# A change to a kernel

A Trainium2 kernel in raw Bass. Each change is traced through the code before it is run; then its result is given, and at the end why.

## The inputs

From the reference program:

~~~python
D_MODEL = 1024
BATCH = 1
SEQ = 256
DEPTH = 2
CHUNK = 64
N_MIXERS = 2
N_LAYERS_A = (DEPTH + 1) // 2
N_LAYERS_B = DEPTH // 2
SGU_BLOCK = 128
SGU_WIDTH = 2 * D_MODEL
SGU_GROUPS = 16
SGU_GROUP_DIM = SGU_WIDTH // SGU_GROUPS
RWKV_HEAD_DIM = 64
RWKV_HEADS = D_MODEL // RWKV_HEAD_DIM
DECAY_LORA = 64
AAA_LORA = 64
MV_LORA = 32
GATE_LORA = 128
FFN_HIDDEN = 4 * D_MODEL
RMS_EPS = 1e-6
LN_EPS = 1e-5
GN_EPS = 64e-5
DEPTH_2 = 1
ATTN_HEADS = 8
HEAD_DIM = 64
ATTN_WIDTH = ATTN_HEADS * HEAD_DIM
Q_BLOCK = 128
POOL_WINDOWS = (2, 4, 8, 16)
POOL_GROUPS = len(POOL_WINDOWS)
POOL_WIDTH = D_MODEL - ATTN_WIDTH
POOL_GROUP_DIM = POOL_WIDTH // POOL_GROUPS
IN_WIDTH = 3 * ATTN_WIDTH + ATTN_HEADS + POOL_WIDTH
N_EXPERT_GROUPS = 4
EXPERTS_PER_GROUP = 8
TOP_K_EXPERT = 2
D_EXPERT = 256
N_MOD = 6
EPS = 1e-6
NEG_INF = -1e30
FGATE_BIAS_INIT = 3.0
_drawn_inputs = setup_inputs
def setup_inputs(seed=0):
    out = dict(first_inputs(seed))
    for name, value in second_inputs(seed + 1).items():
        if name != "x":
            out[name + "_2"] = value
    return out
def setup_inputs(seed=0):
    import zlib
    import numpy as np
    out = dict(_drawn_inputs(seed))
    spreads = {}
    factors = {'sgu_b_in': 4.034,
     'sgu_ln_g': 3.485,
     'sgu_ln_b': 6.029,
     'rwkv_w_lora_a': 8.0,
     'rwkv_w_lora_b': 8.0,
     'rwkv_a0': 3.892,
     'rwkv_k_k': 4.035,
     'rwkv_k_a': 3.482,
     'rwkv_ln_g': 4.721,
     'rwkv_ln_b': 7.67,
     'norm_mix_g_2': 8.0,
     'norm_ffn_g_2': 4.723,
     'norm_final_g_2': 8.534,
     'b_fgate_2': 37.508,
     'pool_scale_2': 2.828,
     'b_router_group_2': 8.0,
     'b_router_expert_2': 8.0}
    for name, (base, spread) in spreads.items():
        noise = np.random.default_rng([zlib.crc32(name.encode()), seed]).standard_normal(out[name].shape)
        drawn = base * np.exp(spread * noise) if base else spread * noise
        out[name] = __import__('jax').numpy.asarray(drawn.astype(out[name].dtype))
    for name, factor in factors.items():
        out[name] = (out[name] * factor).astype(out[name].dtype)
    return out
~~~

## The kernel

This version passes the check below. Parts that the changes do not touch are left out, as marked.

~~~python
from contextlib import ExitStack
import numpy as np
import concourse.bass as bass
from concourse import mybir
F32 = mybir.dt.float32
F32R = mybir.dt.float32r
ALU = mybir.AluOpType
ACT = mybir.ActivationFunctionType
AX = mybir.AxisListType
P = 128
SEQ, D = 256, 1024
TT = SEQ // P
KT = D // P
# ... lines 14 to 18 left out
NCH = SEQ // CH
AH = 8
AW = AH * HD
PG = 4
WINDOWS = (2, 4, 8, 16)
NORMS = [0, 1, 2, 3, 4, "f", 5, "g"]
NG, NE = 4, 8
EXPERTS = NG * NE
DE = 256
NMOD = 6
CAP = 32
# ... lines 30 to 35 stand in the diff
RING = 4
AHEAD = 3
SLOT = 2048
STAGES = [("sgu_v", 8), ("sgu_u", 8), ("sgu_out", 8), ("ffn0", 32), ("rwkv_k", 4), ("rwkv_r", 4),
          ("rwkv_v", 4), ("rwkv_o", 4), ("ffn1", 32), ("in2", 8), ("out2", 4)]
FIRST, PIECES = {}, 0
for _name, _count in STAGES:
    FIRST[_name] = PIECES
    PIECES += _count
COLS = [("norm_mix0", 8), ("norm_mix1", 8), ("norm_ffn0", 8), ("norm_ffn1", 8), ("b_in_u", 16),
        ("sgu_ln_g", 16), ("sgu_ln_b", 16), ("mu", 48), ("w0", 8), ("a0", 8), ("k_k", 8),
# ... lines 47 to 51 left out
CONSTS = [("ident", 128), ("ones", 128), ("strict_lower", 64), ("strict_upper", 64),
# ... lines 53 to 59 left out
def shape_constants():
# ... lines 61 to 63 left out
    put("ident", np.eye(P))
# ... lines 65 to 78 left out
    half = np.arange(P)[:, None] // HD
# ... lines 80 to 93 left out
def attention_constants():
# ... lines 95 to 100 left out
    for odd in range(2):
        base = ODD * odd
        rows[base + AH:base + 2 * AH, 0] = 1.0
        rows[base:base + AH, 1] = 1.0
        for j in range(AH // 2):
            h = 2 * j + odd
# ... lines 107 to 116 left out
def build(nc, a, out):
    with ExitStack() as ctx:
        sems = {}
        def sem(name):
            if name not in sems:
                sems[name] = ctx.enter_context(nc.semaphore(name))
            return sems[name]
# ... lines 124 to 133 left out
        X = sb("X", TT * D)
# ... lines 135 to 145 left out
        Xv = X[:, :].rearrange("p (t d) -> p t d", t=TT)
# ... lines 147 to 157 left out
        ident = cc("ident")
# ... lines 159 to 235 left out
        gates = slot(10).rearrange("p (m d) -> p m d", m=2)
# ... lines 237 to 260 left out
        moe_index = nc.alloc_sbuf_tensor_at("moe_index", [P, EXTRA + 1], mybir.dt.int32, offset=where[0])
        where[0] += 64
        assert where[0] <= nc.sbuf_usable_end, where[0]
        iota = small[:, 384:640]
        slots12 = scr[:, 0:4].rearrange("p (w t) -> p w t", w=2)
        wslot = scr[:, 128:132].rearrange("p (b n) -> p b n", b=2)
        G12 = slot(8)[:, 0:4 * OCT].rearrange("p (w t n) -> p w t n", w=2, t=TT)
        Gw = [slot(8)[:, (4 + 2 * b) * OCT:(6 + 2 * b) * OCT] for b in range(2)]
        token_weight = [arena[:, 11 * SLOT + 204 + 2 * w:11 * SLOT + 206 + 2 * w] for w in range(2)]
        Grs = [slot_r(f"Gr{b}", 9, TT * OCT, TT * OCT * b) for b in range(2)]
        GrT = [tiles(g[:, :], TT) for g in Grs]
        scatter = [slot_r(f"scatter{b}", 9, TT * OCT, TT * OCT * (b + 2)) for b in range(2)]
        picked = [tiles(slot(4 + b)) for b in range(2)]
        e_silu = slot(6)[:, 0:DE].rearrange("p (k f) -> p k f", k=2)
        e_hid = slot(6)[:, DE:2 * DE].rearrange("p (k f) -> p k f", k=2)
        e_hidT = slot(6)[:, 2 * DE:3 * DE].rearrange("p (k s) -> p k s", k=2)
# ... lines 277 to 285 left out
        w_e = [[sb(f"w_e{b}{j}", SLOT, at=ring_at + 4 * SLOT * (3 * b + j)) for j in range(3)] for b in range(4)]
        gate_ahead = [[w_e[0][0][:, :], slot(7)], [w_e[1][0][:, :], slot(1)]]
        Yh, Yl = slot_r("Yh", 0, D), slot_r("Yl", 0, D, D)
# ... lines 289 to 294 left out
        ps = ctx.enter_context(nc.psum_tensor("ps", [P, 8, 512], F32))
# ... lines 296 to 301 left out
        def part(b):
# ... lines 303 to 324 left out
        def _(sp):
# ... lines 326 to 332 left out
            sp.dma_start(ident, a["consts"][:, CST["ident"]:CST["ident"] + P]).then_inc(sem("ident_in"), 16)
# ... lines 334 to 399 left out
            def gate_part_ahead(b, step, v):
                sp.dma_start(gate_ahead[b][step % 2].rearrange("p (o n) -> p o n", o=1),
                             w_expert[0][:, bass.ds(v, 1), :]).then_inc(sem(f"w_ahead{step % 2}"), 16)
            def four_loads(step, v, after_next=None):
                sp.wait_ge(sem("expert_gate_mm"), step)
# ... lines 405 to 412 left out
                sp.wait_ge(sem("gate_up_mm"), step)
                for b in range(FOUR):
                    expert_part(1, b, v[b])
                sp.wait_ge(sem("down_mm"), 2 * step)
# ... lines 417 to 433 left out
            last = EXPERTS // FOUR - 1
# ... lines 435 to 437 left out
            sp.wait_ge(sem("moe_index"), 1)
            more = sp.value_load(moe_index[0:1, EXTRA:EXTRA + 1], min_val=0, max_val=EXTRA)
# ... lines 440 to 450 left out
        def _(pool):
            def lo(n, i=None):
                pool.wait_ge(hi_done, n + 1 if i is None else i * RING + (n + 1))
                pool.tensor_tensor(wlo[n % RING][:, :], raw[n % RING][:, :],
                                   whi[n % RING][:, :].bitcast(F32), ALU.subtract).then_inc(lo_done, 1)
# ... lines 456 to 484 left out
        def _(act):
            def hi(n, i=0, per=0):
# ... lines 487 to 496 left out
                act.activation(whi[n % RING][:, :], raw[n % RING][:, :], ACT.Copy).then_inc(hi_done, 1)
# ... lines 498 to 563 left out
            def ffn(layer, n):
# ... lines 565 to 591 left out
                if layer == 1:
# ... lines 593 to 596 left out
                    for odd in range(2):
                        act.activation(wf_part(0, odd), w_f, ACT.Copy).then_inc(sem("c_sigmoid"), 1)
# ... lines 599 to 602 left out
                act.activation(one_less[:, 0:24], mu[:, 24:48], ACT.Copy, scale=-1.0, bias=1.0).then_inc(sem("lora_mid"), 1)
# ... lines 604 to 615 left out
            def rwkv():
# ... lines 617 to 631 left out
                act.activation(r_mid[64:128, :], ps[64:128, 2, 0:SEQ], ACT.Copy).then_inc(sem("lora_mid"), 1)
# ... lines 633 to 652 left out
                def r_copies(c):
                    act.wait_ge(used, MIX + 4 + c + 1)
                    act.activation(r_r[:, 2 * c:2 * c + 2, :], ps[:, 4 + c, :].rearrange("p (f n) -> p f n", f=2),
                                   ACT.Copy).then_inc(sem("rwkv_copied"), 1)
# ... lines 657 to 706 left out
                for q in range(4):
                    act.activation(r_ktm[:, q // 2, by_heads(q), :], turned(4 + q).rearrange("p (h s) -> p h s", h=8),
                                   ACT.Copy).then_inc(sem("turned"), 1)
                for q in range(4):
                    act.activation(r_AU[:, q // 2, by_heads(q), 0, :], turned(8 + q).rearrange("p (h s) -> p h s", h=8),
                                   ACT.Copy).then_inc(sem("turned"), 1)
                for q in range(4):
                    act.activation(r_gT[:, 2 * q:2 * q + 2, :], turned(12 + q).rearrange("p (f n) -> p f n", f=2), ACT.Copy
# ... lines 715 to 720 left out
                for q in range(4):
                    act.activation(r_AU[:, q // 2, by_heads(q), 1, :], turned(20 + q).rearrange("p (h s) -> p h s", h=8),
                                   ACT.Copy).then_inc(sem("turned"), 1)
                for b in range(8):
                    t, q = b // 4, b % 4
                    act.wait_ge(sem("PS_mm"), b + 1)
                    act.activation(r_PS[:, t, 4 * q:4 * q + 4, :, :],
                                   ps[:, (b + 4) % 8, :].rearrange("p (h w s) -> p h w s", h=4, w=2), ACT.Copy
# ... lines 729 to 740 left out
                for q in range(4):
                    act.wait_ge(sem("y_gated"), q + 1)
                    act.activation(ChT[:, 2 * q:2 * q + 2, :], ps[:, 4 + q, :].rearrange("p (f n) -> p f n", f=2), ACT.Copy
# ... lines 744 to 747 left out
            def gates_and_mixer():
                act.wait_ge(sem("ada_used"), 27)
                act.dma_start(gates[:, 0, :], a["b_ada_2"][:, 2 * D:3 * D].to_broadcast([P, D])
                              ).then_inc(sem("gate_in"), 16)
                act.dma_start(gates[:, 1, :], a["b_ada_2"][:, 5 * D:6 * D].to_broadcast([P, D])
# ... lines 753 to 781 left out
                for c in range(4):
                    act.wait_ge(used, IN + c + 1)
                    act.activation((qT if c < 2 else kT)[:, 2 * (c % 2):2 * (c % 2) + 2, :],
                                   ps[:, 4 + c, :].rearrange("p (f n) -> p f n", f=2), ACT.Copy,
# ... lines 786 to 794 left out
                def exponentials(p):
                    for h in (2 * p, 2 * p + 1):
                        act.wait_ge(sem("att_max"), h + 1)
                        for t, at in ((0, slice(0, P)), (1, slice(P, 3 * P))):
# ... lines 799 to 802 left out
                def token_copies(dst, first):
                    for t in range(TT):
                        act.activation(dst[:, t, :], ps[:, first + t, :], ACT.Copy).then_inc(sem("in2_copied"), 1)
                def pool_high(g):
                    act.wait_ge(sem("pmix_mm"), g + 1)
                    act.activation(C2hT[:, 4 + g, :], ps[:, 6 + g % 2, SEQ:2 * SEQ], ACT.Copy, scale=colv("pool_scale", g)
# ... lines 809 to 826 left out
                for j in range(2):
                    act.wait_ge(sem("att_tp"), j + 1)
                    act.activation(C2h[:, 512 * j:512 * (j + 1)], ps[:, 6 + j, :], ACT.Copy).then_inc(sem("c2_hi"), 1)
            def moe():
                act.dma_start(iota, a["iota"]).then_inc(sem("iota_in"), 16)
# ... lines 832 to 834 left out
                for t in range(TT):
                    act.activation(XhT[:, t, :], x_normal[:, t, :], ACT.Copy).then_inc(sem("x_hi"), 1)
                act.dma_start(finrow, a["norm_final_g_2"].unsqueeze(0).to_broadcast([P, D])
                              ).then_inc(sem("fin_in"), 16)
                act.wait_ge(sem("ro_logits"), 1)
                act.activation(ro[:, 72:80], ro[:, 72:80], ACT.Exp).then_inc(sem("ro_exp"), 1)
                act.wait_ge(sem("ro_logits"), 2)
                act.activation(ro[:, 200:202], ro[:, 200:202], ACT.Exp).then_inc(sem("ro_exp"), 1)
                def copy_picked(buf, part, bank):
                    for f in range(2):
                        k = 2 * part + f
                        ins = act.activation(picked[buf][:, k, :], ps[:, bank, OCT * f:OCT * (f + 1)],
                                             ACT.Identity, scale=gain2[:, 8 + k:9 + k], bias=modcol[:, 24 + k:25 + k])
                    ins.then_inc(sem("picked"), 1)
# ... lines 849 to 876 stand in the diff
            ffn(1, FIRST["ffn1"])
            gates_and_mixer()
            moe()
        @block.vector
        def _(dve):
            chained = [0]
            chain = sem("dve_chain")
            def do(ins):
                chained[0] += 1
                ins.then_inc(chain, 1)
            def settle():
                dve.wait_ge(chain, chained[0])
            def scales(m):
                for t in range(TT):
# ... lines 891 to 896 left out
                    else:
                        dve.tensor_scalar(tiles(diag[:, :], TT)[:, t, :], ident, rstd[:, t:t + 1], None, ALU.mult
                                          ).then_inc(sem("norm_xn"), 1)
            def lows(m, gain):
                for j in range(KT):
                    dve.wait_ge(sem("norm_hi"), 4 * m + j // 2 + 1)
                    dve.scalar_tensor_tensor(HlT[:, j, :], ps[:, 4 + j // 2, 256 * (j % 2):256 * (j % 2 + 1)], gain(j),
                                             HhT[:, j, :].bitcast(F32), ALU.mult, ALU.subtract
                                             ).then_inc(sem("norm_h"), 1)
            def add_to_x(name, parts, last):
                before = ACC_BEFORE[name] + (21 if name in ("ffn0", "ffn1") else 0)
                for b in parts:
                    if b < 3:
                        dve.wait_ge(acc_done, before + b + 1)
                    else:
                        dve.wait_ge(used, last)
                    dve.tensor_tensor(part(b), ps[:, b, :], part(b), ALU.add).then_inc(x_part, 1)
# ... lines 914 to 918 left out
            dve.tensor_tensor(wlo[0][:, :], raw[0][:, :], whi[0][:, :].bitcast(F32), ALU.subtract).then_inc(lo_done, 1)
# ... lines 920 to 952 left out
            for t in range(TT):
                dve.tensor_scalar(v[:, t, :], v[:, t, :], bna[:, 2 * t:2 * t + 1], rstd[:, t:t + 1],
                                  ALU.subtract, ALU.mult).then_inc(sem("v_norm"), 1)
# ... lines 956 to 969 left out
            def gate_low(q):
                at = slice(512 * (q % 2), 512 * (q % 2) + 512)
                dve.wait_ge(sem("gate_hi"), q + 1)
                dve.tensor_tensor(Al[:, at], ps[:, 4 + q % 4, :], Ah[:, at].bitcast(F32), ALU.subtract
# ... lines 974 to 980 left out
            def ffn(layer):
# ... lines 982 to 984 left out
                def squared(i, j):
# ... lines 986 to 990 left out
                    dve.tensor_tensor(Fl[:, 512 * j:512 * (j + 1)], hidden, Fh[:, 512 * j:512 * (j + 1)].bitcast(F32),
                                      ALU.subtract).then_inc(sem("ffn_hid"), 1)
# ... lines 993 to 997 left out
                def low(n):
                    dve.wait_ge(hi_done, n + 1)
                    dve.tensor_tensor(wlo[n % RING][:, :], raw[n % RING][:, :], whi[n % RING][:, :].bitcast(F32), ALU.subtract
                                      ).then_inc(lo_vector, 1)
                def ada(r, j):
                    unit = 3 * r + j
                    at, k = unit // KT, unit % KT
                    section, buf = macc[:, SLOT * at:SLOT * (at + 1)], slot(8 + j)
                    dve.wait_ge(sem(f"ada_in{j}"), 16 * r + 16)
                    if k == 0:
                        ins = dve.tensor_scalar(section, buf, cact[:, k:k + 1], None, ALU.mult)
                    else:
                        dve.wait_ge(sem("ada_used"), unit + 3)
                        ins = dve.scalar_tensor_tensor(section, buf, cact[:, k:k + 1], section, ALU.mult, ALU.add)
# ... lines 1012 to 1025 left out
                if layer == 1:
# ... lines 1027 to 1034 left out
                    for odd in range(2):
                        dve.wait_ge(sem("c_sigmoid"), 2 + odd)
# ... lines 1037 to 1048 left out
            def rwkv():
# ... lines 1050 to 1087 left out
                dve.tensor_tensor(slot(5), slot(6), slot(5), ALU.subtract).then_inc(sem("cum_excl"), 1)
# ... lines 1089 to 1173 left out
                def beside(lv, i):
# ... lines 1175 to 1184 left out
                    if lv == 3:
# ... lines 1186 to 1188 left out
                        dve.tensor_tensor(v, v, per_eight(mean, i), ALU.subtract).then_inc(sem("v_parts"), 1)
# ... lines 1190 to 1239 left out
                for pair in ((0, 1), (2, 3)):
                    for b in pair:
                        dve.wait_ge(sem("y_sq"), b + 1)
                        dve.tensor_reduce(var[:, 8 * b:8 * (b + 1)], eight(r_sq, b), AX.X, ALU.add).then_inc(sem("gn_var"), 1)
# ... lines 1244 to 1259 left out
                def low(q):
                    dve.wait_ge(sem("y_hi"), q + 1)
                    dve.tensor_tensor(ClT[:, 2 * q:2 * q + 2, :], ps[:, 4 + q, :].rearrange("p (f n) -> p f n", f=2),
                                      ChT[:, 2 * q:2 * q + 2, :].bitcast(F32), ALU.subtract).then_inc(sem("rwkv_T"), 1)
# ... lines 1264 to 1288 left out
            def gated_add(before, last):
                tmp = tiles(slot(4), 4)
                for b in range(4):
                    if b < 3:
                        dve.wait_ge(acc_done, before + b + 1)
                    else:
                        dve.wait_ge(used, last)
# ... lines 1296 to 1298 left out
                    dve.tensor_tensor(part(b), part(b), tmp[:, b, :], ALU.add).then_inc(x_part, 1)
            def mixer2():
# ... lines 1301 to 1400 left out
                for j in range(2):
                    dve.wait_ge(sem("c2_hi"), 4 + j + 1)
                    dve.tensor_tensor(C2l[:, 512 * j:512 * (j + 1)], ps[:, 6 + j, :], C2h[:, 512 * j:512 * (j + 1)].bitcast(F32),
                                      ALU.subtract).then_inc(sem("c2_lo"), 1)
                settle()
                gated_add(ACC_BEFORE["out2"], PIECES)
            def moe():
# ... lines 1408 to 1416 left out
                prod = ro[:, 256:256 + TT * EXPERTS].rearrange("p (t g e) -> p t g e", t=TT, g=NG)
                comb = ro[:, 384:384 + TT * EXPERTS].rearrange("p (t g e) -> p t g e", t=TT, g=NG)
# ... lines 1419 to 1423 left out
                def first_max(dst, src, top_value, n):
                    desc = cc("descending", 8 - n, n).unsqueeze(1).to_broadcast([P, TT, n])
                    step(dst, src, spread(top_value, n), ALU.is_equal)
                    step(dst, dst, desc, ALU.mult)
                    do(dve.tensor_reduce(rank, dst, AX.X, ALU.max))
                    settle()
                    step(dst, dst, spread(rank, n), ALU.is_equal)
# ... lines 1431 to 1433 left out
                do(dve.tensor_reduce(gmax, lg, AX.X, ALU.max))
                settle()
                dve.tensor_tensor(gexp, lg, spread(gmax, NG), ALU.subtract).then_inc(sem("ro_logits"), 1)
                first_max(gone, lg, gmax, NG)
                step(prod, le, gone.unsqueeze(3).to_broadcast([P, TT, NG, NE]), ALU.mult)
                do(dve.tensor_reduce(sel, prod.rearrange("p t g e -> p t e g"), AX.X, ALU.add))
                settle()
                do(dve.tensor_reduce(m1, sel, AX.X, ALU.max))
# ... lines 1442 to 1445 left out
                do(dve.tensor_reduce(m2, work, AX.X, ALU.max))
                settle()
                dve.tensor_tensor(e2, m2, m1, ALU.subtract).then_inc(sem("ro_logits"), 1)
# ... lines 1449 to 1453 left out
                over, limit = ro[:, 576:800].rearrange("p (n e) -> p n e", e=EXPERTS), ro[:, 960:967]
                table = ro[:, 256:256 + EXTRA * EXPERTS].rearrange("p (o e) -> p o e", e=EXPERTS)
                index = ro[:, 968:968 + EXTRA]
# ... lines 1457 to 1463 left out
                do(dve.tensor_scalar(base, iota[:, 0:EXPERTS], float(CAP), None, ALU.mult))
                do(dve.tensor_scalar(limit, iota[:, 1:8], float(CAP), None, ALU.mult))
                for t in range(TT):
                    dve.wait_ge(sem("x_hi"), t + 1)
                    do(dve.tensor_tensor(XlT[:, t, :], x_normal[:, t, :], XhT[:, t, :].bitcast(F32), ALU.subtract))
# ... lines 1469 to 1473 left out
                do(dve.tensor_scalar(beyond, at_slot, float(CAP), None, ALU.is_gt))
                do(dve.tensor_tensor(over, count.unsqueeze(1).to_broadcast([P, 7, EXPERTS]),
                                     limit.unsqueeze(2).to_broadcast([P, 7, EXPERTS]), ALU.is_gt))
                settle()
                do(dve.tensor_reduce(extra, over.rearrange("p n e -> p e n"), AX.X, ALU.add))
                settle()
                do(dve.tensor_tensor_scan(upto, cc("ones", 0, EXPERTS), extra, 0.0, ALU.mult, ALU.add))
                settle()
                do(dve.tensor_tensor(first, upto, extra, ALU.subtract))
                settle()
                do(dve.tensor_scalar(first, first, float(CAP), float(EXPERTS * CAP - CAP), ALU.mult, ALU.add))
                settle()
                do(dve.tensor_tensor(first, first, base, ALU.subtract))
                settle()
                def per_token(ap):
                    return ap.unsqueeze(1).to_broadcast([P, TT, EXPERTS])
# ... lines 1490 to 1494 left out
                for n, dst in enumerate((sel1, sel2)):
                    do(dve.tensor_reduce(slots12[:, n, :], dst, AX.X, ALU.add))
                settle()
                do(dve.tensor_scalar(slots12, slots12, 1.0, None, ALU.subtract))
                settle()
                for t in range(TT):
                    do(dve.tensor_scalar(G12[:, 1, t, :], iota, slots12[:, 1, t:t + 1], None, ALU.is_equal))
                settle()
                for t in range(TT):
                    ins = dve.scalar_tensor_tensor(GrT[0][:, t, :], iota, slots12[:, 0, t:t + 1], G12[:, 1, t, :],
                                                   ALU.is_equal, ALU.add)
                    if t < TT - 1:
                        do(ins)
                ins.then_inc(sem("one_hot"), 1)
                dve.wait_ge(sem("ro_exp"), 1)
                do(dve.tensor_reduce(top, gexp, AX.X, ALU.add))
# ... lines 1511 to 1520 left out
                dve.wait_ge(sem("one_hot"), 1)
                for n in range(2):
                    for t in range(TT):
                        do(dve.tensor_scalar(G12[:, n, t, :], iota, slots12[:, n, t:t + 1], token_weight[n][:, t:t + 1],
                                             ALU.is_equal, ALU.mult))
                settle()
                do(dve.tensor_tensor(Gw[0], G12[:, 0].rearrange("p t n -> p (t n)"),
                                     G12[:, 1].rearrange("p t n -> p (t n)"), ALU.add))
                settle()
                do(dve.tensor_scalar(slots12, slots12, float(OCT), None, ALU.subtract))
                do(dve.tensor_copy(Yh[:, :], zeros_bf[:, 0:1].to_broadcast([P, D])))
                do(dve.tensor_copy(scatter[1][:, :], zeros_bf[:, 0:1].to_broadcast([P, TT * OCT])))
                dve.tensor_copy(Yl[:, :], zeros_bf[:, 0:1].to_broadcast([P, D])).then_inc(sem("Y_lo"), 1)
                do(dve.tensor_tensor(table, upto.unsqueeze(1).to_broadcast([P, EXTRA, EXPERTS]),
                                     iota[:, 0:EXTRA].unsqueeze(2).to_broadcast([P, EXTRA, EXPERTS]), ALU.is_le))
                settle()
                do(dve.tensor_reduce(index, table, AX.X, ALU.add))
                settle()
                do(dve.tensor_scalar(index, index, float(EXPERTS - 1), None, ALU.min))
# ... lines 1540 to 1593 stand in the diff
                dve.wait_ge(sem("fin_in"), 32)
                for t in range(TT):
                    dve.wait_ge(sem("norm_std"), TT * nth("g") + t - 1)
                    do(dve.reciprocal(rstd[:, t:t + 1], std[:, t:t + 1]))
                    settle()
                    dve.scalar_tensor_tensor(Xv[:, t, :], Xv[:, t, :], rstd[:, t:t + 1], finrow, ALU.mult, ALU.mult
                                             ).then_inc(sem("out_ready"), 1)
            def transposed_split(name, dh, dl):
                for q in range(4):
                    dve.wait_ge(sem(f"{name}_tp"), q + 1)
                    both = slice(2 * q, 2 * q + 2)
# ... lines 1605 to 1607 left out
                    dve.tensor_tensor(dl[:, both, :], src, dh[:, both, :].bitcast(F32),
                                      ALU.subtract).then_inc(sem(f"{name}_T"), 1)
# ... lines 1610 to 1615 left out
        def _(pe):
# ... lines 1617 to 1626 left out
            def feature_tiles(n, bank, xh, xl, wait_k=None):
                wh, wl = piece(whi, n, KT), piece(wlo, n, KT)
                for f in range(2):
                    for k in range(KT):
                        if wait_k and f == 0:
                            wait_k(k)
                        c = slice(P * f, P * (f + 1))
# ... lines 1634 to 1636 left out
            def first_tiles(n, bank, xh, xl, wait_k=None, free=None):
                wh, wl = piece(whi, n, KT), piece(wlo, n, KT)
                for k in range(KT):
# ... lines 1640 to 1643 left out
                    for f in range(2):
                        c = slice(P * f, P * (f + 1))
# ... lines 1646 to 1650 left out
            def token_tiles(n, bank, xh, xl, half, wait_k=None, ts=range(TT)):
                wh, wl = piece(whi, n, 4), piece(wlo, n, 4)
                for t in ts:
                    for k in range(4):
                        if wait_k and t == 0:
                            wait_k(4 * half + k)
                        c = slice(P * t, P * (t + 1))
# ... lines 1658 to 1660 left out
            def accumulate(n, xh, xl, first, last, mark=False, ts=range(TT)):
                wh, wl = piece(whi, n, 2), piece(wlo, n, 2)
                for t in ts:
                    for half in range(2):
                        for k in range(2):
                            c = slice(P * t, P * (t + 1))
                            w = slice(512 * half, 512 * (half + 1))
                            ins = mm3(ps[:, 2 * t + half, :], xh[:, k, c], xl[:, k, c], wh[:, k, w], wl[:, k, w],
                                      first and k == 0, last and k == 1)
# ... lines 1670 to 1676 left out
            def norm(m):
                x = {4: scaled_x, 5: x_normal}.get(m, Xv)
                def turned(t, j):
                    return pe.matmul(ps[:, 4 + j // 2, 256 * (j % 2) + P * t:256 * (j % 2) + P * (t + 1)],
                                     x[:, t, P * j:P * (j + 1)], ident if m == 5 else tiles(diag[:, :], TT)[:, t, :],
# ... lines 1682 to 1727 left out
            for q in range(8):
                n = have(FIRST["sgu_out"] + q)
                pe.wait_ge(sem("gate_y"), q + 1)
                at = slice(512 * (q % 2), 512 * (q % 2) + 512)
# ... lines 1732 to 2079 left out
            def mixer2():
# ... lines 2081 to 2113 left out
                def prob_transposes(p):
                    pe.wait_ge(sem("att_exp"), 2 * p + 2)
                    for h in (2 * p, 2 * p + 1):
                        for b in range(3):
                            ins = pe.transpose(ps[:, 2 * (p % 2) + h % 2, P * b:P * (b + 1)], prob(h)[:, P * b:P * (b + 1)],
                                               ident)
# ... lines 2120 to 2141 left out
                def out_transposes():
                    for t in range(TT):
# ... lines 2144 to 2146 left out
                        for j in range(4):
                            ins = pe.transpose(ps[:, 6 + j // 2, SEQ * (j % 2) + P * t:SEQ * (j % 2) + P * (t + 1)],
                                               att_out[:, t, P * j:P * (j + 1)], ident)
# ... lines 2150 to 2207 left out
            def moe():
# ... lines 2209 to 2220 left out
                for t in range(TT):
                    for s_ in range(TT):
                        pe.matmul(ps[:, 7, EXPERTS * t:EXPERTS * (t + 1)], cum[:, s_, P * t:P * (t + 1)],
                                  chosen[:, s_, :], start=s_ == 0, stop=s_ == TT - 1)
                for s_ in range(TT):
                    ins = pe.matmul(ps[:, 7, 64:64 + EXPERTS], cc("ones"), chosen[:, s_, :],
# ... lines 2227 to 2230 left out
                def gather(buf, part, bank):
                    for f in range(2):
                        k = 2 * part + f
                        n = 0
                        for x in (XhT, XlT):
                            for t in range(TT):
                                ins = pe.matmul(ps[:, bank, OCT * f:OCT * (f + 1)], x[:, t, P * k:P * (k + 1)],
                                                GrT[buf][:, t, :], start=n == 0, stop=n == 3)
                                n += 1
                    ins.then_inc(sem("gather_mm"), 1)
                def scatter_transposes(buf, bank):
                    for pair in range(2):
                        for t in range(TT):
                            ins = pe.transpose(ps[:, bank, SEQ * pair + P * t:SEQ * pair + P * (t + 1)],
                                               tiles(Gw[buf], TT)[:, t, P * pair:P * (pair + 1)], ident)
                    ins.then_inc(sem("scatter_tp"), 1)
                def scatter_add(buf, pair, finish=False):
                    for t in range(TT):
                        w = scatter[buf][:, SEQ * pair + P * t:SEQ * pair + P * (t + 1)]
                        for half in range(2):
                            h = slice(512 * half, 512 * (half + 1))
                            pe.matmul(ps[:, 2 * t + half, :], w, Yh[:, h], start=False, stop=False,
                                      skip_group_check=True)
                            ins = pe.matmul(ps[:, 2 * t + half, :], w, Yl[:, h], start=False, stop=finish,
                                            skip_group_check=True)
                            if finish:
                                ins.then_inc(sem("moe_done"), 1)
# ... lines 2258 to 2319 stand in the diff
            ffn(0, FIRST["ffn0"])
            rwkv()
            ffn(1, FIRST["ffn1"])
            mixer2()
            moe()
def kernel(**inputs):
    import concourse.bacc as bacc
    from concourse.bass_utils import run_bass_kernel_spmd
    def columns(v):
        return np.asarray(v, np.float32).reshape(-1, P).T
# ... lines 2330 to 2332 left out
    parts = {"norm_mix0": g["norm_mix_g"][0], "norm_mix1": g["norm_mix_g"][1],
# ... lines 2334 to 2340 left out
    placed = {name: columns(v) for name, v in parts.items()}
    placed["norm_ffn2"] = interleaved(parts["norm_ffn2"])
    b_ada = parts["b_ada"].reshape(NMOD, D)
# ... lines 2344 to 2346 left out
    arrays["iota"] = np.ascontiguousarray(np.broadcast_to(np.arange(OCT, dtype=np.float32), (P, OCT)))
# ... lines 2348 to 2366 left out
~~~

## The check

Each version is built for the chip and then run in the instruction-level simulator with its race detector on. The run must end, and the outputs must be finite and agree with the reference within bounds. A version can fail by a data race, a semaphore race, a deadlock, NaN or inf, wrong values, a read of memory that it has not written, or a refusal by the build. The simulator fills memory that was never written with NaN and refuses most reads of bytes that still belong to an earlier tile. The race detector takes semaphore waits and drains, with what follows from them, as order. Queue order serves between TensorE's matmuls and transposes, except in the row-tile case below; on another engine it does not order a compute instruction's write after an earlier compute instruction's read, whatever the distance. It also counts as data races, when nothing orders them, two engines on one PSUM bank and 32-partition quadrant, reads included; two matmuls from different row tiles of one tiling mode into one bank and quadrant; and two Pool instructions in which different Q7 cores both read or both write the same 16 partitions, the cores being counted from each operand's start partition. A wait on an engine's compute instruction covers its earlier compute instructions. Most reads of SBUF or PSUM bytes last written under another tensor's name are refused, padding included.

## Change 1, to the kernel above

~~~diff
--- before.py
+++ after.py
@@ -30,6 +30,7 @@
 FOUR = 4
 OCT = 8 * CAP
 EXTRA = 16
+OCTS, EXTRA_OCTS = EXPERTS // 8, EXTRA // 8
 EPS, LN_EPS, GN_EPS = 1e-6, 1e-5, 64e-5
 KAPPA = float(np.exp(-0.5))
 NEG = -1e30
@@ -849,28 +850,31 @@
                 for part in range(4):
                     act.wait_ge(sem("gather_mm"), part + 1)
                     copy_picked(0, part, (6, 4, 5, 7)[part])
-                def two_octs(i):
-                    for q in range(2):
-                        for pr in range(2):
-                            m = 2 * q + pr
-                            act.wait_ge(sem("gate_up_mm"), i * 4 + (m + 1))
-                            act.activation(e_silu, ps[:, 6, 0:DE].rearrange("p (f k) -> p k f", k=2), ACT.Silu
-                                           ).then_inc(sem("e_silu"), 1)
-                            for odd in range(2):
-                                act.wait_ge(sem("gather_mm"), i * 8 + (4 * q + 2 * pr + 5 + odd))
-                                copy_picked(1 - q, 2 * pr + odd, 7)
-                            act.wait_ge(sem("scatter_copied"), i * 2 + (q + 1))
-                            for half in range(2):
-                                act.wait_ge(sem("Y_scaled"), i * 8 + (2 * m + half + 1))
-                                act.activation(Yh[:, 512 * half:512 * (half + 1)], ps[:, 4 + half, :], ACT.Copy
-                                               ).then_inc(sem("Y_hi"), 1)
-                act.wait_ge(sem("moe_index"), 1)
-                more = act.value_load(moe_index[0:1, EXTRA:EXTRA + 1], min_val=0, max_val=EXTRA)
-                with act.Fori(0, EXPERTS // 16) as i:
-                    two_octs(i)
+                def next_picked(o, parts):
+                    for part in parts:
+                        act.wait_ge(sem("gather_mm"), 4 * (o + 1) + part + 1)
+                        copy_picked(1 - o % 2, part, 7)
+                def oct(o, last):
+                    for pr in range(2):
+                        m = 2 * o + pr
+                        act.wait_ge(sem("gate_up_mm"), m + 1)
+                        act.activation(e_silu, ps[:, 6, 0:DE].rearrange("p (f k) -> p k f", k=2), ACT.Silu
+                                       ).then_inc(sem("e_silu"), 1)
+                        if not last:
+                            next_picked(o, (2 * pr, 2 * pr + 1))
+                        for half in range(2):
+                            act.wait_ge(sem("Y_scaled"), 2 * m + half + 1)
+                            act.activation(Yh[:, 512 * half:512 * (half + 1)], ps[:, 4 + half, :], ACT.Copy
+                                           ).then_inc(sem("Y_hi"), 1)
+                for o in range(OCTS):
+                    if o == OCTS - 1:
+                        act.wait_ge(sem("moe_index"), 1)
+                        more = act.value_load(moe_index[0:1, EXTRA:EXTRA + 1], min_val=0, max_val=EXTRA)
+                    oct(o, o == OCTS - 1)
                 with act.If(more > 0):
-                    with act.Fori(EXPERTS // 16, (EXPERTS + EXTRA) // 16) as i:
-                        two_octs(i)
+                    next_picked(OCTS - 1, range(4))
+                    for o in range(OCTS, OCTS + EXTRA_OCTS):
+                        oct(o, o == OCTS + EXTRA_OCTS - 1)
                 act.activation(scr[:, 100:101], eps, ACT.Sqrt)
                 squares("g", 6)
             rwkv()
@@ -1540,54 +1544,57 @@
                 settle()
                 do(dve.tensor_copy(moe_index[:, 0:EXTRA], index))
                 dve.tensor_copy(moe_index[:, EXTRA:EXTRA + 1], upto[:, EXPERTS - 1:EXPERTS]).then_inc(sem("moe_index"), 1)
-                def two_octs(i):
-                    for q in range(2):
-                        for pr in range(2):
-                            m = 2 * q + pr
-                            if pr == 0:
-                                for w in range(2):
-                                    for t in range(TT):
-                                        ins = dve.tensor_scalar(G12[:, w, t, :], iota, slots12[:, w, t:t + 1],
-                                                                token_weight[w][:, t:t + 1], ALU.is_equal, ALU.mult)
-                                ins.then_inc(sem("next_slots"), 1)
-                                dve.wait_ge(sem("next_slots"), i * 6 + (3 * q + 1))
-                                dve.tensor_scalar(slots12, slots12, float(OCT), None, ALU.subtract
-                                                  ).then_inc(sem("next_slots"), 1)
-                                dve.tensor_tensor(Gw[1 - q], G12[:, 0].rearrange("p t n -> p (t n)"),
-                                                  G12[:, 1].rearrange("p t n -> p (t n)"), ALU.add
-                                                  ).then_inc(sem("next_slots"), 1)
-                                dve.wait_ge(sem("next_slots"), i * 6 + (3 * q + 3))
-                                dve.tensor_scalar(Grs[1 - q][:, :], Gw[1 - q], 0.0, None, ALU.is_gt
-                                                  ).then_inc(sem("one_hot"), 1)
-                            dve.wait_ge(sem("e_silu"), i * 4 + (m + 1))
-                            dve.tensor_tensor(e_hid, ps[:, 6, DE:2 * DE].rearrange("p (f k) -> p k f", k=2), e_silu,
-                                              ALU.mult).then_inc(sem("e_hid"), 1)
-                            if pr == 0:
-                                dve.wait_ge(sem("scatter_tp"), i * 2 + (q + 1))
-                                dve.tensor_scalar(scatter[q][:, :], ps[:, 7, :], 0.0, None, ALU.is_gt)
-                                dve.tensor_reduce(wslot[:, q, :], ps[:, 7, :].rearrange("p (b n) -> p b n", b=2), AX.X,
-                                                  ALU.add).then_inc(sem("scatter_copied"), 1)
-                            dve.wait_ge(sem("hidT_mm"), i * 4 + (m + 1))
-                            dve.tensor_copy(e_hidT, ps[:, 6, 0:DE].rearrange("p (k s) -> p k s", k=2)
-                                            ).then_inc(sem("e_hidT"), 1)
-                            for half in range(2):
-                                h = slice(512 * half, 512 * (half + 1))
-                                dve.wait_ge(sem("down_mm"), i * 8 + (2 * m + half + 1))
-                                dve.scalar_tensor_tensor(ps[:, 4 + half, :], ps[:, 4 + half, :], wslot[:, q, pr:pr + 1],
-                                                         gates[:, 1, h], ALU.mult, ALU.mult).then_inc(sem("Y_scaled"), 1)
-                            for half in range(2):
-                                h = slice(512 * half, 512 * (half + 1))
-                                dve.wait_ge(sem("Y_hi"), i * 8 + (2 * m + half + 1))
-                                ins = dve.tensor_tensor(Yl[:, h], ps[:, 4 + half, :], Yh[:, h].bitcast(F32), ALU.subtract)
-                            ins.then_inc(sem("Y_lo"), 1)
-                settle()
-                dve.wait_ge(sem("moe_index"), 1)
-                more = dve.value_load(moe_index[0:1, EXTRA:EXTRA + 1], min_val=0, max_val=EXTRA)
-                with dve.Fori(0, EXPERTS // 16) as i:
-                    two_octs(i)
+                def next_one_hot(o):
+                    buf = 1 - o % 2
+                    for w in range(2):
+                        for t in range(TT):
+                            ins = dve.tensor_scalar(G12[:, w, t, :], iota, slots12[:, w, t:t + 1],
+                                                    token_weight[w][:, t:t + 1], ALU.is_equal, ALU.mult)
+                    ins.then_inc(sem("next_slots"), 1)
+                    dve.wait_ge(sem("next_slots"), 3 * o + 1)
+                    dve.tensor_scalar(slots12, slots12, float(OCT), None, ALU.subtract).then_inc(sem("next_slots"), 1)
+                    dve.tensor_tensor(Gw[buf], G12[:, 0].rearrange("p t n -> p (t n)"),
+                                      G12[:, 1].rearrange("p t n -> p (t n)"), ALU.add).then_inc(sem("next_slots"), 1)
+                    dve.wait_ge(sem("next_slots"), 3 * o + 3)
+                    dve.tensor_scalar(Grs[buf][:, :], Gw[buf], 0.0, None, ALU.is_gt).then_inc(sem("one_hot"), 1)
+                def oct(o, last):
+                    q = o % 2
+                    if not last:
+                        next_one_hot(o)
+                    for pr in range(2):
+                        m = 2 * o + pr
+                        if pr == 0:
+                            dve.wait_ge(sem("scatter_tp"), o + 1)
+                            dve.tensor_scalar(scatter[q][:, :], ps[:, 7, :], 0.0, None, ALU.is_gt)
+                            dve.tensor_reduce(wslot[:, q, :], ps[:, 7, :].rearrange("p (b n) -> p b n", b=2), AX.X,
+                                              ALU.add).then_inc(sem("scatter_copied"), 1)
+                        dve.wait_ge(sem("e_silu"), m + 1)
+                        dve.tensor_tensor(e_hid, ps[:, 6, DE:2 * DE].rearrange("p (f k) -> p k f", k=2), e_silu,
+                                          ALU.mult).then_inc(sem("e_hid"), 1)
+                        dve.wait_ge(sem("hidT_mm"), m + 1)
+                        dve.tensor_copy(e_hidT, ps[:, 6, 0:DE].rearrange("p (k s) -> p k s", k=2)
+                                        ).then_inc(sem("e_hidT"), 1)
+                        dve.wait_ge(sem("scatter_copied"), o + 1)
+                        for half in range(2):
+                            h = slice(512 * half, 512 * (half + 1))
+                            dve.wait_ge(sem("down_mm"), 2 * m + half + 1)
+                            dve.scalar_tensor_tensor(ps[:, 4 + half, :], ps[:, 4 + half, :], wslot[:, q, pr:pr + 1],
+                                                     gates[:, 1, h], ALU.mult, ALU.mult).then_inc(sem("Y_scaled"), 1)
+                        for half in range(2):
+                            h = slice(512 * half, 512 * (half + 1))
+                            dve.wait_ge(sem("Y_hi"), 2 * m + half + 1)
+                            ins = dve.tensor_tensor(Yl[:, h], ps[:, 4 + half, :], Yh[:, h].bitcast(F32), ALU.subtract)
+                        ins.then_inc(sem("Y_lo"), 1)
+                settle()
+                for o in range(OCTS):
+                    if o == OCTS - 1:
+                        dve.wait_ge(sem("moe_index"), 1)
+                        more = dve.value_load(moe_index[0:1, EXTRA:EXTRA + 1], min_val=0, max_val=EXTRA)
+                    oct(o, o == OCTS - 1)
                 with dve.If(more > 0):
-                    with dve.Fori(EXPERTS // 16, (EXPERTS + EXTRA) // 16) as i:
-                        two_octs(i)
+                    next_one_hot(OCTS - 1)
+                    for o in range(OCTS, OCTS + EXTRA_OCTS):
+                        oct(o, o == OCTS + EXTRA_OCTS - 1)
                 for b in range(4):
                     dve.wait_ge(sem("moe_done"), b + 1)
                     dve.tensor_tensor(part(b), ps[:, b, :], part(b), ALU.add).then_inc(x_part, 1)
@@ -2258,62 +2265,70 @@
                 pe.wait_ge(sem("one_hot"), 1)
                 for part in range(4):
                     gather(0, part, (6, 4, 5, 7)[part])
-                def two_octs(i):
-                    for q in range(2):
-                        for pr in range(2):
-                            m = 2 * q + pr
-                            for j in range(2):
-                                if j == 0:
-                                    pe.wait_ge(sem(f"w_ahead{m % 2}"), i * 64 + 32 * (m // 2 + 1))
-                                    pe.wait_ge(sem("w_in0"), i * 128 + 32 * (m + 1))
-                                else:
-                                    pe.wait_ge(sem("w_in1"), i * 256 + 64 * (m + 1))
-                                for k in range(KT):
-                                    if pr == 0 and j == 0 and k % 2 == 0:
-                                        pe.wait_ge(sem("picked"), i * 8 + (4 * q + k // 2 + 1))
-                                    for b in range(FOUR):
-                                        w = gate_ahead[b][m % 2] if j == 0 and b < 2 else w_e[b][j][:, :]
-                                        w = w.rearrange("p (k n) -> p k n", k=KT)
-                                        at = P * pr + CAP * b
-                                        ins = pe.matmul(ps[CAP * b:CAP * (b + 1), 6, DE * j:DE * (j + 1)],
-                                                        picked[q][:, k, at:at + CAP], w[:, k, :],
-                                                        start=k == 0, stop=k == KT - 1)
-                                ins.then_inc(sem("gate_up_mm" if j else "expert_gate_mm"), 1)
-                            pe.wait_ge(sem("Y_lo"), i * 4 + (m + 1))
-                            if pr == 0:
-                                scatter_transposes(q, 7)
-                            else:
-                                pe.wait_ge(sem("scatter_copied"), i * 2 + (q + 1))
-                            scatter_add(1 - q if pr == 0 else q, 1 - pr)
-                            pe.wait_ge(sem("e_hid"), i * 4 + (m + 1))
+                def next_gather(o, parts):
+                    for part in parts:
+                        if part == 0:
+                            pe.wait_ge(sem("one_hot"), o + 2)
+                            pe.wait_ge(sem("scatter_copied"), o + 1)
+                        else:
+                            pe.wait_ge(sem("picked"), 4 * (o + 1) + part)
+                        gather(1 - o % 2, part, 7)
+                def projections(o, pr, j):
+                    m = 2 * o + pr
+                    if j == 0:
+                        pe.wait_ge(sem(f"w_ahead{m % 2}"), 32 * (m // 2 + 1))
+                        pe.wait_ge(sem("w_in0"), 32 * (m + 1))
+                    else:
+                        pe.wait_ge(sem("w_in1"), 64 * (m + 1))
+                    for k in range(KT):
+                        if pr == 0 and j == 0 and k % 2 == 0:
+                            pe.wait_ge(sem("picked"), 4 * o + k // 2 + 1)
+                        for b in range(FOUR):
+                            w = gate_ahead[b][m % 2] if j == 0 and b < 2 else w_e[b][j][:, :]
+                            w = w.rearrange("p (k n) -> p k n", k=KT)
+                            at = P * pr + CAP * b
+                            ins = pe.matmul(ps[CAP * b:CAP * (b + 1), 6, DE * j:DE * (j + 1)],
+                                            picked[o % 2][:, k, at:at + CAP], w[:, k, :],
+                                            start=k == 0, stop=k == KT - 1)
+                    ins.then_inc(sem("gate_up_mm" if j else "expert_gate_mm"), 1)
+                def oct(o, last):
+                    q = o % 2
+                    for pr in range(2):
+                        m = 2 * o + pr
+                        projections(o, pr, 0)
+                        pe.wait_ge(sem("Y_lo"), m + 1)
+                        if pr == 0:
+                            scatter_transposes(q, 7)
+                        else:
+                            pe.wait_ge(sem("scatter_copied"), o + 1)
+                        scatter_add(1 - q if pr == 0 else q, 1 - pr)
+                        if not last:
+                            next_gather(o, (2 * pr, 2 * pr + 1))
+                        projections(o, pr, 1)
+                        pe.wait_ge(sem("e_hid"), m + 1)
+                        for k in range(2):
+                            ins = pe.transpose(ps[:, 6, P * k:P * (k + 1)], e_hid[:, k, :], ident)
+                        ins.then_inc(sem("hidT_mm"), 1)
+                        pe.wait_ge(sem("e_hidT"), m + 1)
+                        pe.wait_ge(sem("w_in2"), 64 * (m + 1))
+                        for half in range(2):
                             for k in range(2):
-                                ins = pe.transpose(ps[:, 6, P * k:P * (k + 1)], e_hid[:, k, :], ident)
-                            ins.then_inc(sem("hidT_mm"), 1)
-                            if pr == 0:
-                                pe.wait_ge(sem("one_hot"), i * 2 + (q + 2))
-                                pe.wait_ge(sem("scatter_copied"), i * 2 + (q + 1))
-                            else:
-                                pe.wait_ge(sem("picked"), i * 8 + (4 * q + 6))
-                            gather(1 - q, 2 * pr, 7)
-                            pe.wait_ge(sem("picked"), i * 8 + (4 * q + 2 * pr + 5))
-                            gather(1 - q, 2 * pr + 1, 7)
-                            pe.wait_ge(sem("e_hidT"), i * 4 + (m + 1))
-                            pe.wait_ge(sem("w_in2"), i * 256 + 64 * (m + 1))
-                            for half in range(2):
-                                for k in range(2):
-                                    for b in range(FOUR):
-                                        w = w_e[b][2][:, :].rearrange("p (k n) -> p k n", k=2)
-                                        ins = pe.matmul(ps[CAP * b:CAP * (b + 1), 4 + half, :],
-                                                        e_hidT[:, k, CAP * b:CAP * (b + 1)],
-                                                        w[:, k, 512 * half:512 * (half + 1)], start=k == 0, stop=k == 1)
-                                ins.then_inc(sem("down_mm"), 1)
-                pe.wait_ge(sem("moe_index"), 1)
-                more = pe.value_load(moe_index[0:1, EXTRA:EXTRA + 1], min_val=0, max_val=EXTRA)
-                with pe.Fori(0, EXPERTS // 16) as i:
-                    two_octs(i)
+                                for b in range(FOUR):
+                                    w = w_e[b][2][:, :].rearrange("p (k n) -> p k n", k=2)
+                                    ins = pe.matmul(ps[CAP * b:CAP * (b + 1), 4 + half, :],
+                                                    e_hidT[:, k, CAP * b:CAP * (b + 1)],
+                                                    w[:, k, 512 * half:512 * (half + 1)], start=k == 0, stop=k == 1)
+                            ins.then_inc(sem("down_mm"), 1)
+                for o in range(OCTS):
+                    if o == OCTS - 1:
+                        pe.wait_ge(sem("moe_index"), 1)
+                        more = pe.value_load(moe_index[0:1, EXTRA:EXTRA + 1], min_val=0, max_val=EXTRA)
+                    oct(o, o == OCTS - 1)
                 with pe.If(more > 0):
-                    with pe.Fori(EXPERTS // 16, (EXPERTS + EXTRA) // 16) as i:
-                        two_octs(i)
+                    pe.wait_ge(sem("Y_lo"), EXPERTS // FOUR + 1)
+                    next_gather(OCTS - 1, range(4))
+                    for o in range(OCTS, OCTS + EXTRA_OCTS):
+                        oct(o, o == OCTS + EXTRA_OCTS - 1)
                     pe.wait_ge(sem("Y_lo"), (EXPERTS + EXTRA) // FOUR + 1)
                 pe.wait_ge(sem("Y_lo"), EXPERTS // FOUR + 1)
                 scatter_add(1, 1, True)
~~~

### Trace

1. The diff, hunk by hunk.
 - Constants: adds `OCTS = 4`, `EXTRA_OCTS = 2`.
 - ACT: `two_octs` under `Fori` becomes `next_picked` and an unrolled `oct(o, last)`. It touches banks 6, 7, 4, 5, `picked`, `e_silu` and `Yh`, and semaphores `gate_up_mm`, `gather_mm`, `picked`, `Y_scaled`, `Y_hi`. The ACT wait on `scatter_copied` is dropped, and `value_load` moves to the last regular oct.
 - DVE: `two_octs` becomes `next_one_hot` and `oct`. It touches `G12`, `slots12`, `Gw`, `Grs`, `scatter`, `wslot` and banks 4 to 7. The scatter copy moves before `e_hid`, and a wait on `scatter_copied` is added before the row scaling.
 - PE: `next_gather`, `projections`, `oct`. The gathers of the next oct move from after the hidden transposes to between the gate projection (j=0) and the up projection (j=1).

2. Constants. `EXPERTS // 8` is 32 // 8 = 4 and `EXTRA // 8` is 2. With two steps of four experts per oct, m runs 0..7 and then 8..11, which agrees with the closing `pe.wait_ge(sem("Y_lo"), (EXPERTS + EXTRA) // FOUR + 1)`, 13. These names allocate nothing.

3. Are the initial counts right at the entry to `oct(0)`? PE gathers parts 0..3 into banks 6, 4, 5, 7, raising `gather_mm` to 4. ACT answers with `copy_picked(0, part, ...)`, raising `picked` to 4. DVE has raised `one_hot` to 1 and, through the zero copies, `Y_lo` to 1. Each number stands before any changed loop runs.

4. DVE, o=0, `next_one_hot(0)`: buf is 1. `G12` is written after `settle()`, which covers the earlier add that read it. `next_slots` reaches 1, then `slots12` is lowered after `dve.wait_ge(sem("next_slots"), 3 * o + 1)`, so the earlier reads of `slots12` are complete. The sum into `Gw[1]` also follows that wait. `next_slots` reaches 3, and `Grs[1]` is written after the wait for 3, raising `one_hot` to 2. PE reads only `Gw[0]` and `Grs[0]` up to that point, so there is no overlap here. DVE then waits for `scatter_tp` 1.

5. PE, o=0, pr=0, `projections(0, 0, 0)`. The waits are `w_ahead0` at 32, `w_in0` at 32, and `picked` at 1, 2, 3, 4 for k = 0, 2, 4, 6. The first of these also protects bank 6, whose gathered part 0 was read by ACT. All can be met from the four initial copies; the loads come from code that is left out. The increment at the end is `ins.then_inc(sem("gate_up_mm" if j else "expert_gate_mm"), 1)`. With j=0 it raises `expert_gate_mm` to 1 and leaves `gate_up_mm` at 0.

6. PE next waits for `Y_lo` 1, which holds, and transposes `Gw[0]` into bank 7. The fourth `picked` had already been awaited, so ACT's last read of bank 7 is ordered before this write. `scatter_add(1, 1)` uses the zeroed `scatter[1]`, `Yh` and `Yl`, whose increment `Y_lo` covers the earlier DVE copies. `scatter_tp` becomes 1; DVE reads bank 7 twice and raises `scatter_copied` to 1.

7. PE then calls `next_gather(0, (0, 1))`, since `last` is false. Part 0 waits for `one_hot` 2 and `scatter_copied` 1, both reached by steps 4 and 6. `gather(1, 0, 7)` runs and raises `gather_mm` to 5. Part 1 meets `pe.wait_ge(sem("picked"), 4 * (o + 1) + part)`, a wait for 4 + 1 = 5. `picked` is 4. Who supplies the fifth increment?

8. The fifth increment is the `copy_picked(1, 0, 7)` that ACT issues from `next_picked(0, (0, 1))`, after `gather_mm` 5. In ACT's program, `oct(0)` opens with `act.wait_ge(sem("gate_up_mm"), m + 1)`, a wait for 1, then issues the `Silu`, and only then runs `next_picked`. ACT's program must therefore pass `gate_up_mm` >= 1 before it can issue that copy.

9. Who raises `gate_up_mm` to 1? The only printed increment is the one in `projections` with j=1. In PE's program `projections(o, pr, 1)` stands after `next_gather(o, (2 * pr, 2 * pr + 1))`. PE is stopped inside that call at `picked` >= 5. The cycle is: PE waits for `picked` 5, which needs ACT past `gate_up_mm` 1, which needs PE past `picked` 5.

10. Could something break the cycle? The wait for part 1 is a sequencer wait in PE's own stream, and the later MATMULs cannot pass it: the Trainium skill's TensorE page says that only LDWEIGHTS are pulled ahead, while MATMULs start and complete in program order. Nor does ACT go on past its wait, as the skill gives its queue as strict FIFO. Another incrementer would help, but `picked` is raised only in `copy_picked` and `gate_up_mm` only in `projections` among printed lines. SP mentions `gate_up_mm` only as `sp.wait_ge(sem("gate_up_mm"), step)`. No branch skips the point either: o=0 is not last, and it runs for every input.

11. Contrast with the removed order. There PE ran j=0 and j=1 for the step first, so `gate_up_mm` was raised before any gather for the next oct; the waits on `picked` at `i * 8 + (4 * q + 2 * pr + 5)` came after the hidden transposes. ACT's sequence of `gate_up_mm`, `Silu`, picked copies suited that order. The change moved PE's gathers but ACT still puts `gate_up_mm` first. The cycle is thus a product of the move.

12. The rest, briefly. DVE at this point waits for `e_silu` 1, which ACT has not issued, so it is held as well and cannot release either party. The new wait `dve.wait_ge(sem("scatter_copied"), o + 1)` orders the `wslot` read after its write and would be met. ACT's dropped wait on `scatter_copied` stood before the writes to `Yh`, and a write to `Yh` still follows `Y_scaled`, thus `down_mm`, thus PE's earlier `scatter_add`. For a middle trip such as o=1, part 1 would wait for `picked` 9 with `gate_up_mm` 3 needed, the same shape; at pr=1, part 2 waits for `picked` 4(o+1)+2, which the first half supplies, and part 3 repeats the cycle. On the last oct, o=3, no gather is issued, and inside the `If` `next_gather(3, range(4))` meets `next_picked(3, range(4))` with no `gate_up_mm` wait between, so that place is consistent.

13. Operands: all ops and APs are carried over from the removed body with only indices altered, and no allocation is added. Nothing printed before the stop in step 7 shows an unordered access or an unwritten read.

14. Weighing: the cycle between PE and ACT at o=0, pr=0 is certain on every schedule and arrives in the first oct, before any later possible race. The run is expected to stop with PE at `picked` >= 5 and ACT at `gate_up_mm` >= 1.

Verdict before the run: it deadlocks (chance of passing: 3 in 100).

### Result

The version deadlocked.

~~~text
DeadlockException: Deadlock detected!
simulate(): machine quiescent with 54 timeline(s) still parked — deadlock:
  core 0 I-10130: parked on SemWait { wait: SyncWait { sync_type: semaphore, id: 96, ant_name: Some("barrier_Pool_Activation_PE_DVE_SP_gather"), wait_mode: sem_ge_imm, wait_value: Some(4), wait_reg: None }, receive_overhead_ns: 8 }
  core 0 I-1914: parked on SemWait { wait: SyncWait { sync_type: semaphore, id: 126, ant_name: Some("gate_up_mm"), wait_mode: sem_ge_imm, wait_value: Some(1), wait_reg: None }, receive_overhead_ns: 8 }
  core 0 I-3258: parked on SemWait { wait: SyncWait { sync_type: semaphore, id: 207, ant_name: Some("e_silu"), wait_mode: sem_ge_imm, wait_value: Some(1), wait_reg: None }, receive_overhead_ns: 7 }
[cut]
~~~

## Trying a fix

Steps 7 to 9 and 12 found this: ACT is parked at `gate_up_mm` 1 and DVE at `e_silu` 1, while PE's wait for `picked` 5 lies in the cut part. ACT must copy the parts before that wait, which keeps PE's moved gathers.

~~~diff
--- before.py
+++ after.py
@@ -858,9 +858,9 @@
                     for pr in range(2):
                         m = 2 * o + pr
+                        if not last:
+                            next_picked(o, (2 * pr, 2 * pr + 1))
                         act.wait_ge(sem("gate_up_mm"), m + 1)
                         act.activation(e_silu, ps[:, 6, 0:DE].rearrange("p (f k) -> p k f", k=2), ACT.Silu
                                        ).then_inc(sem("e_silu"), 1)
-                        if not last:
-                            next_picked(o, (2 * pr, 2 * pr + 1))
                         for half in range(2):
                             act.wait_ge(sem("Y_scaled"), 2 * m + half + 1)
~~~

ACT now follows PE's order: two gathers, two copies, then the up projection and `Silu`. `gather_mm` and `picked` keep their counts. The copies write the buffer whose last projections precede those gathers, and bank 7 alternates through `picked` and `scatter_copied`. `e_silu` is rewritten only after `Y_scaled` of the step before. The last octs and the `If` have matching orders. The remaining risk is SP's left-out load order or a race that the deadlock hid. Chance of passing: 88 in 100.

The patched version passed the check.

The run confirms that the swap removes the cycle and shows no second fault; the patched version was not run on a chip. The patch cures the fault and keeps PE's moved gathers. "ACT must copy the parts before that wait" is too wide: the copies of parts 0 and 2 suffice. The hunk gives up a `Silu` ahead of the copy of part 1 or 3. No other printed place needs mending.

## Why change 1 failed

What decides the case is an order rule read from the code: the answer that a gather needs may not stand, in ACT's program, behind a wait for an increment that PE makes only after that gather. The removed body kept it, since PE did both projections before that step's gathers for the next oct. A chip would hang too (not run): the Trainium skill's page on hangs names an unsatisfiable set of semaphore waits as a cause.

The trace in hindsight. The forecast before the change was right, by the real cause: steps 7 to 9 decided it, and they hold. One side remark is false: step 3, "Each number stands before any changed loop runs". PE enters `oct(0)` with no wait on `picked` or `Y_lo`; the waits inside it give that order. Step 12's DVE wait on `e_silu` is confirmed by the message. The loads behind `w_ahead0` and `w_in0` in step 5 rest on left-out lines. No second fault was named. The pass settles, for the simulator, the dropped ACT wait on `scatter_copied`, which the patched version also lacks.

To carry over. When work of one engine is moved ahead of the instruction that raises a semaphore, check that the partner engine's program does not wait for that increment before the answer the moved work needs.
